# Output-projection tail ahead of the router: PSUM banks of the last half-projections and warm-up matmuls, and scratch placement of the residual sum-of-squares

A Trainium2 kernel in raw Bass, reviewed for correctness before it was run.

## The reference

~~~python
import jax, jax.numpy as jnp
from jax import lax
import numpy as np
D_MODEL = 1024
BATCH = 1
SEQ = 256
DEPTH = 1
EPS = 1e-6
ROPE_THETA = 500000.0
Q_BLOCK = 128
MLA_HEADS = 8
MLA_Q_LORA = 256
MLA_KV_LORA = 128
MLA_NOPE = 64
MLA_ROPE = 32
MLA_V = 64
DSA_HEADS = 8
DSA_HEAD_DIM = 64
DSA_ROT = DSA_HEAD_DIM // 4
IDX_HEADS = 8
IDX_DIM = 64
IDX_ROT = IDX_DIM // 4
TOPK_MAX = 256
N_EXPERTS = 32
TOP_K = 4
D_FF = 1024
SWIGLU_LIMIT = 7.0
SWIGLU_ALPHA = 1.702
EXPERT_BLOCK = 256
IN_SPLITS = (MLA_Q_LORA, MLA_KV_LORA, MLA_ROPE,
             DSA_HEADS * DSA_HEAD_DIM, DSA_HEAD_DIM, DSA_HEAD_DIM,
             IDX_HEADS * IDX_DIM, IDX_DIM, IDX_HEADS,
             D_MODEL, D_MODEL)
D_IN = 256 + 128 + 32 + 512 + 64 + 64 + 512 + 64 + 8 + D_MODEL + D_MODEL
kernel_name = 'hybrid_mla_dsa_gated_moe_block'
def rms_norm(x, g):
    xf = x.astype(jnp.float32)
    y = xf * lax.rsqrt(jnp.mean(xf * xf, axis=-1, keepdims=True) + EPS)
    return (y * g.astype(jnp.float32)).astype(x.dtype)
def rope_partial(x, pos, rot_dim):
    half = rot_dim // 2
    inv_freq = ROPE_THETA ** (-jnp.arange(half, dtype=jnp.float32) / half)
    ang = pos.astype(jnp.float32)[:, :, None, None] * inv_freq
    cos, sin = jnp.cos(ang), jnp.sin(ang)
    x1 = x[..., :half].astype(jnp.float32)
    x2 = x[..., half:rot_dim].astype(jnp.float32)
    rot = jnp.concatenate([x1 * cos - x2 * sin, x2 * cos + x1 * sin], axis=-1).astype(x.dtype)
    return jnp.concatenate([rot, x[..., rot_dim:]], axis=-1)
def split_cols(z, sizes):
    outs, off = [], 0
    for s in sizes:
        outs.append(z[..., off:off + s])
        off += s
    return outs
def to_blocks(a, nb):
    return a.reshape(a.shape[0], nb, Q_BLOCK, *a.shape[2:]).swapaxes(0, 1)
def from_blocks(o):
    nb, b = o.shape[0], o.shape[1]
    return o.swapaxes(0, 1).reshape(b, nb * Q_BLOCK, -1)
def mla_branch(c_q, c_kv, k_pe, pos, q_norm_g, w_uq, kv_norm_g, w_ukv):
    B, S, _ = c_q.shape
    nb = S // Q_BLOCK
    q = (rms_norm(c_q, q_norm_g) @ w_uq).reshape(B, S, MLA_HEADS, MLA_NOPE + MLA_ROPE)
    q_nope = q[..., :MLA_NOPE]
    q_pe = rope_partial(q[..., MLA_NOPE:], pos, MLA_ROPE)
    kv = (rms_norm(c_kv, kv_norm_g) @ w_ukv).reshape(B, S, MLA_HEADS, MLA_NOPE + MLA_V)
    k_nope, v = kv[..., :MLA_NOPE], kv[..., MLA_NOPE:]
    k_rot = rope_partial(k_pe[:, :, None, :], pos, MLA_ROPE)[:, :, 0]
    key_pos = jnp.arange(S)
    scale = (MLA_NOPE + MLA_ROPE) ** -0.5
    def attend_block(args):
        i, qn, qp = args
        s = (jnp.einsum('bqhd,bkhd->bhqk', qn, k_nope)
             + jnp.einsum('bqhr,bkr->bhqk', qp, k_rot)).astype(jnp.float32) * scale
        q_pos = i * Q_BLOCK + jnp.arange(Q_BLOCK)
        s = jnp.where(key_pos[None, :] <= q_pos[:, None], s, -jnp.inf)
        p = jax.nn.softmax(s, axis=-1).astype(v.dtype)
        return jnp.einsum('bhqk,bkhd->bqhd', p, v)
    out = lax.map(attend_block, (jnp.arange(nb), to_blocks(q_nope, nb), to_blocks(q_pe, nb)))
    return from_blocks(out)
def dsa_branch(q, k, v, q_idx, k_idx, w_idx, pos):
    B, S, _ = q.shape
    nb = S // Q_BLOCK
    topk = min(TOPK_MAX, S // 4)
    q = rope_partial(q.reshape(B, S, DSA_HEADS, DSA_HEAD_DIM), pos, DSA_ROT)
    k = rope_partial(k[:, :, None, :], pos, DSA_ROT)[:, :, 0]
    q_idx = rope_partial(q_idx.reshape(B, S, IDX_HEADS, IDX_DIM), pos, IDX_ROT)
    k_idx = rope_partial(k_idx[:, :, None, :], pos, IDX_ROT)[:, :, 0]
    w_idx = w_idx.astype(jnp.float32) * IDX_HEADS ** -0.5
    key_pos = jnp.arange(S)
    gather_rows = jax.vmap(lambda table, idx: table[idx])
    def attend_block(args):
        i, qb, qib, wib = args
        q_pos = i * Q_BLOCK + jnp.arange(Q_BLOCK)
        causal = key_pos[None, :] <= q_pos[:, None]
        rel = jax.nn.relu(jnp.einsum('bqhd,bkd->bqhk', qib, k_idx).astype(jnp.float32) * IDX_DIM ** -0.5)
        score = jnp.einsum('bqh,bqhk->bqk', wib, rel)
        score = jnp.where(causal[None], score, -jnp.inf)
        _, sel = lax.top_k(score, topk)
        valid = sel <= q_pos[None, :, None]
        k_sel = gather_rows(k, sel)
        v_sel = gather_rows(v, sel)
        s = jnp.einsum('bqhd,bqkd->bhqk', qb, k_sel).astype(jnp.float32) * DSA_HEAD_DIM ** -0.5
        s = jnp.where(valid[:, None], s, -jnp.inf)
        p = jax.nn.softmax(s, axis=-1).astype(v.dtype)
        return jnp.einsum('bhqk,bqkd->bqhd', p, v_sel)
    out = lax.map(attend_block, (jnp.arange(nb), to_blocks(q, nb), to_blocks(q_idx, nb), to_blocks(w_idx, nb)))
    return from_blocks(out)
def moe_ffn(h, router_w, router_b, w_gu, b_gu, w_d, b_d):
    B, S, D = h.shape
    t = h.reshape(B * S, D)
    n_tok = t.shape[0]
    n_assign = n_tok * TOP_K
    n_blk = -(-n_assign // EXPERT_BLOCK) + N_EXPERTS
    logits = (t @ router_w + router_b).astype(jnp.float32)
    top_logit, top_e = lax.top_k(logits, TOP_K)
    gate = jax.nn.softmax(top_logit, axis=-1)
    flat_e = top_e.reshape(-1)
    order = jnp.argsort(flat_e)
    e_sorted = flat_e[order]
    tok_sorted = order // TOP_K
    gate_sorted = gate.reshape(-1)[order]
    counts = jnp.bincount(flat_e, length=N_EXPERTS)
    padded = (counts + EXPERT_BLOCK - 1) // EXPERT_BLOCK * EXPERT_BLOCK
    pad_end = jnp.cumsum(padded)
    pad_start = pad_end - padded
    sort_start = jnp.cumsum(counts) - counts
    dest = pad_start[e_sorted] + jnp.arange(n_assign) - sort_start[e_sorted]
    xbuf = jnp.zeros((n_blk * EXPERT_BLOCK, D), t.dtype).at[dest].set(t[tok_sorted])
    blk_e = jnp.minimum(jnp.searchsorted(pad_end, jnp.arange(n_blk) * EXPERT_BLOCK, side='right'), N_EXPERTS - 1)
    def expert_block(args):
        xb, e = args
        gu = xb @ w_gu[e] + b_gu[e]
        glu = jnp.minimum(gu[:, :D_FF], SWIGLU_LIMIT)
        lin = jnp.clip(gu[:, D_FF:], -SWIGLU_LIMIT, SWIGLU_LIMIT)
        act = glu * jax.nn.sigmoid(SWIGLU_ALPHA * glu) * (lin + 1.0)
        return act @ w_d[e] + b_d[e]
    ybuf = lax.map(expert_block, (xbuf.reshape(n_blk, EXPERT_BLOCK, D), blk_e))
    y = ybuf.reshape(-1, D)[dest] * gate_sorted[:, None].astype(t.dtype)
    out = jax.ops.segment_sum(y, tok_sorted, num_segments=n_tok)
    return out.reshape(B, S, D)
def setup_inputs(seed: int = 0) -> dict:
    key = jax.random.key(seed)
    ks = jax.random.split(key, 20)
    f32 = jnp.float32
    L = DEPTH
    def nrm(k, shape, scale):
        return jax.random.normal(k, shape, f32) * scale
    def gain(k, shape):
        return 1.0 + 0.1 * jax.random.normal(k, shape, f32)
    return {
        'x': nrm(ks[0], (BATCH, SEQ, D_MODEL), 1.0),
        'positions': jnp.tile(jnp.arange(SEQ, dtype=jnp.int32)[None, :], (BATCH, 1)),
        'attn_norm_g': gain(ks[1], (L, D_MODEL)),
        'w_in': nrm(ks[2], (L, D_MODEL, D_IN), D_MODEL ** -0.5),
        'mla_q_norm_g': gain(ks[3], (L, MLA_Q_LORA)),
        'mla_w_uq': nrm(ks[4], (L, MLA_Q_LORA, MLA_HEADS * (MLA_NOPE + MLA_ROPE)), MLA_Q_LORA ** -0.5),
        'mla_kv_norm_g': gain(ks[5], (L, MLA_KV_LORA)),
        'mla_w_ukv': nrm(ks[6], (L, MLA_KV_LORA, MLA_HEADS * (MLA_NOPE + MLA_V)), MLA_KV_LORA ** -0.5),
        'w_branch_mla': nrm(ks[7], (L, MLA_HEADS * MLA_V, D_MODEL), (MLA_HEADS * MLA_V) ** -0.5),
        'w_branch_dsa': nrm(ks[8], (L, DSA_HEADS * DSA_HEAD_DIM, D_MODEL), (DSA_HEADS * DSA_HEAD_DIM) ** -0.5),
        'w_out': nrm(ks[9], (L, D_MODEL, D_MODEL), D_MODEL ** -0.5),
        'ffn_norm_g': gain(ks[10], (L, D_MODEL)),
        'router_w': nrm(ks[11], (L, D_MODEL, N_EXPERTS), D_MODEL ** -0.5),
        'router_b': nrm(ks[12], (L, N_EXPERTS), 0.01),
        'w_gate_up': nrm(ks[13], (L, N_EXPERTS, D_MODEL, 2 * D_FF), D_MODEL ** -0.5),
        'b_gate_up': nrm(ks[14], (L, N_EXPERTS, 2 * D_FF), 0.02),
        'w_down': nrm(ks[15], (L, N_EXPERTS, D_FF, D_MODEL), D_FF ** -0.5),
        'b_down': nrm(ks[16], (L, N_EXPERTS, D_MODEL), 0.02),
        'final_norm_g': gain(ks[17], (D_MODEL,)),
    }
def reference(x, positions, attn_norm_g, w_in, mla_q_norm_g, mla_w_uq, mla_kv_norm_g, mla_w_ukv,
              w_branch_mla, w_branch_dsa, w_out, ffn_norm_g, router_w, router_b,
              w_gate_up, b_gate_up, w_down, b_down, final_norm_g):
    for l in range(DEPTH):
        h = rms_norm(x, attn_norm_g[l])
        z = h @ w_in[l]
        (c_q, c_kv, k_pe, q_b, k_b, v_b, q_idx, k_idx, w_idx, gate_a, gate_b) = split_cols(z, IN_SPLITS)
        y_a = mla_branch(c_q, c_kv, k_pe, positions, mla_q_norm_g[l], mla_w_uq[l], mla_kv_norm_g[l], mla_w_ukv[l])
        y_b = dsa_branch(q_b, k_b, v_b, q_idx, k_idx, w_idx, positions)
        merged = (jax.nn.sigmoid(gate_a) * (y_a @ w_branch_mla[l])
                  + jax.nn.sigmoid(gate_b) * (y_b @ w_branch_dsa[l]))
        x = x + merged @ w_out[l]
        x = x + moe_ffn(rms_norm(x, ffn_norm_g[l]), router_w[l], router_b[l],
                        w_gate_up[l], b_gate_up[l], w_down[l], b_down[l])
    return rms_norm(x, final_norm_g)
_drawn_inputs = setup_inputs
def setup_inputs(seed=0):
    import zlib
    import numpy as np
    out = dict(_drawn_inputs(seed))
    spreads = {}
    factors = {'b_gate_up': 5.161, 'b_down': 5.973}
    for name, (base, spread) in spreads.items():
        noise = np.random.default_rng([zlib.crc32(name.encode()), seed]).standard_normal(out[name].shape)
        drawn = base * np.exp(spread * noise) if base else spread * noise
        out[name] = __import__('jax').numpy.asarray(drawn.astype(out[name].dtype))
    for name, factor in factors.items():
        out[name] = (out[name] * factor).astype(out[name].dtype)
    return out
~~~

## The kernel before

This version failed with a data race:

~~~text
RaceCondition: Single-core race (core 0)
WRITE(sq) without proper synchronization with prior op WRITE(sq) which is Activation instruction #120, but this WRITE is only synchronized with Activation instructions through #119.
Prior Instruction I-2102 : ACT Activation wait:S[x1_ok]>=1 out=[dt.float32@sq_set:[[1024, 128], [1, 512]], dt.float32@stat_set+7:[[16, 128], [1, 1]]] in=[dt.float32@x_res_set:[[2048, 128], [1, 512]], 0, 0.03125, 0] func=ActivationFunctionType.Square  update:S[f_sq]++1
Current Instruction I-2104 : ACT Activation wait:S[x1_ok]>=2 out=[dt.float32@sq_set:[[1024, 128], [1, 512]], dt.float32@stat_set+9:[[16, 128], [1, 1]]] in=[dt.float32@x_res_set+1024:[[2048, 128], [1, 512]], 0, 0.03125, 0] func=ActivationFunctionType.Square  update:S[f_sq]++1
~~~

Parts that the change does not touch are left out, as marked.

~~~python
from contextlib import ExitStack
import numpy as np
import concourse.bass as bass
from concourse import mybir
ALU = mybir.AluOpType
ACT = mybir.ActivationFunctionType
AXX = mybir.AxisListType.X
F32 = mybir.dt.float32
F32R = mybir.dt.float32r
I32 = mybir.dt.int32
P = 128
TOKENS, D = 256, 1024
TT = TOKENS // P
EPS = 1e-6
THETA = 500000.0
NEG = -1.0e30
REMOVED = -3.0e38
ABSENT = 3.0e38
HEADS = 8
Q_LORA, KV_LORA, NOPE, ROPE, V_DIM = 256, 128, 64, 32, 64
QK = NOPE + ROPE
HD, ROT = 64, 16
TOPK = min(256, TOKENS // 4)
GATES_AT = Q_LORA + KV_LORA + ROPE + 2 * HEADS * HD + 3 * HD + HEADS
D_IN = GATES_AT + 2 * D
C_QB = Q_LORA + KV_LORA + ROPE
C_KB = C_QB + HEADS * HD
C_QI = C_KB + 2 * HD
C_KI = C_QI + HEADS * HD
EXPERTS, EXP_K, FF = 32, 4, 1024
LIMIT, ALPHA = 7.0, 1.702
SLOTS = 64
CHUNKS = TOKENS // SLOTS
TABLE = EXPERTS * (CHUNKS + 1)
KC = D // P
BLK = 512
UNIT = KC * BLK
HALF = BLK // 2
RING = 6
FRONT_UNITS = 13
GU_UNITS, DN_UNITS = 4, 2
UNITS = GU_UNITS + DN_UNITS
SLOTS_W = 2 * UNITS
HALVED = (0, 1, 4, 5)
PARTS = {7: 2, 8: 2, 9: 4, 10: 4, 11: 4}
ORDER = (6, 7, 1, 8, 2, 3, 4, 9, 10, 5, 0, 11)
Z_UNITS = [[(C_QI, 512)], [(C_KB, 128), (C_KI, HD + HEADS)], [(C_QB, 512)], [(0, C_QB)]]
BATCHES = [(0, (0, 1, 2, 3)), (0, (4, 5, 6, 7)),
           (1, (0, 1)), (1, (2, 3)), (1, (4, 5)), (1, (6, 7))]
PAIR_BATCHES = [(0, (0, 2, 4, 6)), (0, (1, 3, 5, 7)),
                (1, (0, 2)), (1, (1, 3)), (1, (4, 6)), (1, (5, 7))]
Z_FIRST = (slice(0, 2), slice(2, 4), slice(4, KC))
WARM = (2, 1, 2)
GATES_IDX = (2,)
GATES_ATT = (0, 1, 2, 3, 4, 5, 6, 7, 8, 9, 10)
GATES_FIRST = (6, 8, 10)
CONST = {"ident": P, "ones": P, "slot": P, "before": P, "causal": P, "invfreq": ROPE // 2}
CONST_AT = {}
for _name, _n in CONST.items():
    CONST_AT[_name] = sum(CONST[k] for k in CONST_AT)
KEPT = CONST_AT["before"]
# ... lines 62 to 73 left out
def build(nc, x, positions, attn_norm_g, w_in, mla_q_norm_g, mla_w_uq, mla_kv_norm_g, mla_w_ukv,
# ... lines 75 to 78 left out
    with ctx:
        def sb(name, shape, dt=F32, scope=ctx):
            return scope.enter_context(nc.sbuf_tensor(name, shape, dt))
        def sem(name):
            return ctx.enter_context(nc.semaphore(name))
# ... lines 84 to 166 left out
        B = [ctx.enter_context(nc.psum_tensor(f"bank{i}", [P, BLK], F32)) for i in range(8)]
        ZB, TB, SB, VB = B[0:2], B[2:4], B[4:6], B[6:8]
        TURN = TB + SB
        IDX_BANKS = (SB, TB, SB)
        ACC, GU, PREP, DN = B[0:4], B[4:6], B[6], B[7]
        def const(name, rows=P):
            a = CONST_AT[name]
            if a < KEPT:
# ... lines 175 to 184 left out
        SMALL = 16 * 7
# ... lines 186 to 319 left out
        U_UP, U_G, U_BR, U_WO = 4, 5, 9, 11
# ... lines 321 to 323 left out
        EXTRA = [16 if s in (1, U_UP % RING) else 0 for s in range(RING)]
        LAST_OUT = (U_WO + 1) % RING
# ... lines 326 to 339 left out
        FRONT_LOADS = [len([n for n in range(FRONT_UNITS) if n % RING == s]) for s in range(SLOTS_W)]
# ... lines 341 to 368 left out
        def _(sp):
            sp.dma_start(xs[:, 0, :], x[0, 0:P, :]).then_inc(x_in[0], 16)
            def load_front(n):
                if n >= RING:
# ... lines 373 to 396 left out
                else:
                    for q in range(2):
                        sp.dma_start(last_out[:, q], w_out_v[:, :, BLK + q * HALF:BLK + (q + 1) * HALF]).then_inc(done, 16)
            def load_gate_up(e, u, slot):
                sp.dma_start(raw[:, slot, :], w_gu_v[e, u // 2, :, u % 2 * UNIT:(u % 2 + 1) * UNIT]).then_inc(raw_in[slot], 16)
            def load_down(e, u, slot):
                sp.dma_start(raw[:, slot, :], w_dn_v[e, u]).then_inc(raw_in[slot], 16)
            load_front(0)
            sp.dma_start(xs[:, 1, :], x[0, P:2 * P, :]).then_inc(x_in[1], 16)
            sp.dma_start(cst[:, P:KEPT], consts[:, P:KEPT]).then_inc(rest_in, 16)
            load_front(1)
# ... lines 408 to 512 left out
            for n in range(2):
                at = slice(n * BLK, (n + 1) * BLK)
                sp.wait_ge(o_ok, n + 1)
                sp.dma_start(out[0, 0:P, at], xs[:, 0, at]).then_inc(out_done, 16)
            sp.wait_ge(o_ok, 3)
            sp.dma_start(out[0, P:2 * P, 0:BLK], xs[:, 1, 0:BLK]).then_inc(out_done, 16)
            sp.wait_ge(out_done, 16 * 2 * TT)
        @block.tensor
        def _(pe):
            def gemm(o, lhs, rhs, n, start=True):
                for c in range(n):
                    mm = pe.matmul(o, lhs(c), rhs(c), start=start and c == 0, stop=c == n - 1)
# ... lines 525 to 571 left out
            def scores(b):
                t, heads = BATCHES[b]
                w = P * (t + 1)
                for m, h in enumerate(heads):
                    mm = pe.matmul(SB[b % 2][:, m * w:(m + 1) * w], qmT[:, h, t * P:(t + 1) * P], kmT[:, h, 0:w],
                                   start=True, stop=True)
                mm.then_inc(s_ps, 1)
            def pair_scores(b, banks, signal):
                t = PAIR_BATCHES[b][0]
                w, n = P * (t + 1), len(PAIR_BATCHES[b][1])
                for m in range(n):
                    for k in range(2):
                        h = PAIR_BATCHES[b + k][1][m]
                        rows = slice(HD * k, HD * k + HD)
                        mm = pe.matmul(banks[k][:, m * w:(m + 1) * w], qT[rows, h // 2, t * P:(t + 1) * P], kT[rows, 0:w],
                                       start=True, stop=True)
                        if m == n - 1:
                            mm.then_inc(signal, 1)
# ... lines 590 to 650 left out
            for t in range(TT):
                at = slice(t * P, (t + 1) * P)
                if t:
                    pe.wait_ge(up_a, 2)
# ... lines 655 to 723 left out
                    gate_block()
                if 0 < b < 7:
                    values(b - 1)
                elif b in (8, 10):
                    pair_values(b - 2)
                if b in GATES_ATT and b not in GATES_FIRST:
                    gate_block()
                turn_probs(b)
            def branch(i, mc):
                o = (mlaT, dsaT)[i]
                return gemm(SB[mc % 2][:, i * TOKENS:(i + 1) * TOKENS],
                            lambda c: br_w[i][:, c, mc * P:(mc + 1) * P], lambda c: o[:, c, :], 4)
            landed_front(pe, U_BR)
            pe.wait_ge(pv_ok, 2)
            pe.wait_ge(s_mx, 12)
            branch(0, 0)
            pair_values(10)
            branch(0, 1)
            landed_front(pe, U_BR + 1)
            pe.wait_ge(pv_ok, 4)
            for mc in range(KC):
                if mc >= 2:
                    pe.wait_ge(br_ok, 2 * (mc - 1) - 1)
                    branch(0, mc)
                branch(1, mc).then_inc(br_ps, 1)
            landed_front(pe, U_WO)
            landed_front(pe, U_WO + 1)
            pe.wait_ge(g_ok, 16)
            pe.wait_ge(pT_ok, 12)
            def project(t, n, chunks=range(KC)):
                for c in chunks:
                    if t == 0 and n == 0:
                        pe.wait_ge(br_ok, 2 * (c + 1))
                    w = unit3(U_WO)[:, c, :] if n == 0 else last_out[:, :, c, :]
                    mm = pe.matmul(B[2 * t + n][:, :], mT[:, c, t * P:(t + 1) * P], w, start=c == 0, stop=c == KC - 1)
                if KC - 1 in chunks:
                    mm.then_inc(wo_ps, 1)
            def project_last(q, chunks=range(KC)):
                for c in chunks:
                    mm = pe.matmul(B[3][:, q * HALF:(q + 1) * HALF], mT[:, c, P:2 * P], last_out[:, q, c, :],
                                   start=c == 0, stop=c == KC - 1)
                if KC - 1 in chunks:
                    mm.then_inc(wo_ps, 1)
            def turn_x1(t, chunks, bank, ready):
                pe.wait_ge(x1_ok, ready)
                for k, c in enumerate(chunks):
                    tr = turned(bank[:, k * P:(k + 1) * P], xs[:, t, c * P:(c + 1) * P])
                tr.then_inc(x1T_ps, 1)
            def logits(t, chunks=range(KC)):
                for c in chunks:
                    mm = pe.matmul(B[t][:, 0:EXPERTS], x1T[:, c, t * P:(t + 1) * P], rw[:, c, :], start=c == 0, stop=c == KC - 1)
                if KC - 1 in chunks:
                    mm.then_inc(lg_ps, 1)
            def stay_warm(n):
                for _ in range(n):
                    pe.matmul(B[2][:, 0:P], const("ones"), ident, start=True, stop=True)
            project(0, 0)
            project(1, 0)
            project(0, 1, range(4))
            turn_x1(0, range(4), B[4], 1)
            turn_x1(1, range(4), B[6], 2)
            project(0, 1, range(4, 8))
            project_last(0, range(4))
            turn_x1(0, range(4, 8), B[5], 3)
            pe.wait_ge(x1T_ok, 1)
            pe.wait_ge(rw_ok, 1)
            logits(0, range(4))
            project_last(0, range(4, 8))
            pe.wait_ge(x1T_ok, 3)
            logits(0, range(4, 8))
            project_last(1, range(4))
            turn_x1(1, range(4, 6), B[7], 4)
            project_last(1, range(4, 8))
            logits(1, range(4))
            pe.wait_ge(cst2_in, 16)
            pe.wait_ge(sel_ok, 1)
            pe.matmul(B[4][:, 0:EXPERTS], const("before"), sel[:, 0, :], start=True, stop=True).then_inc(pos_ps, 1)
            turn_x1(1, range(6, 8), B[5], 5)
            pe.wait_ge(x1T_last, 1)
            logits(1, range(4, 6))
            stay_warm(WARM[0])
            pe.wait_ge(x1T_ok, 4)
            logits(1, range(6, 8))
            def gather_first(t):
                for q, bank in enumerate((PREP, B[0])):
                    for half in range(2):
                        at = half * BLK + q * HALF
                        mm = pe.matmul(bank[half * SLOTS:(half + 1) * SLOTS, 0:HALF], onehot[:, t, :],
                                       xs[:, t, at:at + HALF], start=t == 0, stop=t == TT - 1)
                    if t == TT - 1:
                        mm.then_inc((gath_half, gath_ps)[q], 1)
            pe.wait_ge(hot_first, 1)
            gather_first(0)
            stay_warm(WARM[1])
            ones, before = const("ones"), const("before")
            pe.wait_ge(sel_ok, TT)
            pe.matmul(B[7][:, 0:EXPERTS], ones, sel[:, 0, :], start=True, stop=False)
            pe.matmul(B[7][:, 0:EXPERTS], before, sel[:, 1, :], start=False, stop=True).then_inc(pos_ps, 1)
            for t in range(TT):
                mm = pe.matmul(B[4][:, 0:EXPERTS], ones, sel[:, t, :], start=t == 0, stop=t == TT - 1)
            mm.then_inc(tot_ps, 1)
            def gather():
                for t in range(TT):
                    for half in range(2):
                        mm = pe.matmul(PREP[half * SLOTS:(half + 1) * SLOTS, :], onehot[:, t, :],
                                       xs[:, t, half * BLK:(half + 1) * BLK], start=t == 0, stop=t == TT - 1)
                mm.then_inc(gath_ps, 1)
            def turn_tokens(i):
# ... lines 832 to 848 left out
            def start_sums():
                pe.wait_ge(gT_ok, 1)
                pe.wait_ge(bd_in, 16 * 5)
                for t in range(TT):
                    for n in range(2):
                        rows = slice((2 * t + n) * EXPERTS, (2 * t + n + 1) * EXPERTS)
                        mm = pe.matmul(ACC[2 * t + n][:, :], gateT[rows, t * P:(t + 1) * P], bd[rows, n * BLK:(n + 1) * BLK],
                                       start=True, stop=True)
                mm.then_inc(sums_ok, 1)
            def turn_scatter(i):
# ... lines 859 to 862 left out
            def scatter(i):
                pe.wait_ge(sc_ok, i + 1)
                pe.wait_ge(dn_ev, i + 1)
                for t in range(TT):
                    for half in range(2):
                        rows = slice(half * SLOTS, (half + 1) * SLOTS)
                        mm = pe.matmul(ACC[2 * t + half][:, :], scat[rows, t * P:(t + 1) * P], ev[rows, :],
                                       start=False, stop=True, skip_group_check=True)
                    mm.then_inc(scat_ps, 1)
            def gate_up(j, odd, u, parted=False):
# ... lines 873 to 919 left out
            def last_down(j, u, chunks):
# ... lines 921 to 924 left out
                for c in chunks:
                    landed_part(pe, j, place, c)
                    for q, bank in enumerate(GU):
                        for half in range(2):
                            at = c * D + half * BLK + q * HALF
                            mm = pe.matmul(bank[half * SLOTS:(half + 1) * SLOTS, 0:HALF], xT[:, c, u, :], w[:, at:at + HALF],
                                           start=u == 0 and c == 0, stop=u == DN_UNITS - 1 and c == 3)
                        if u == DN_UNITS - 1 and c == 3 and q == 0:
# ... lines 933 to 935 left out
            def last_scatter(i):
                pe.wait_ge(sc_ok, i + 1)
                for q in range(2):
                    pe.wait_ge(dn_ev, i + (q + 1))
                    for t in range(TT):
                        for half in range(2):
                            rows = slice(half * SLOTS, (half + 1) * SLOTS)
                            mm = pe.matmul(ACC[2 * t + half][:, q * HALF:(q + 1) * HALF], scat[rows, t * P:(t + 1) * P],
                                           ev[rows, q * HALF:(q + 1) * HALF], start=False, stop=True, skip_group_check=True)
                        if q == 1:
                            mm.then_inc(scat_ps, 1)
# ... lines 947 to 993 left out
            items = 2 * pairs
            gate_up(pairs - 1, 1, 0, True)
            turn_scatter(items - 3)
            gate_up(pairs - 1, 1, 1, True)
            scatter(items - 3)
            gate_up(pairs - 1, 1, 2, True)
            gate_up(pairs - 1, 1, 3, True)
            down(pairs - 1, 0, 0, True, range(2))
            turn(items - 1)
            down(pairs - 1, 0, 0, True, range(2, 4))
            down(pairs - 1, 0, 1, True)
            turn_scatter(items - 2)
            last_down(pairs - 1, 0, range(2))
# ... lines 1007 to 1013 left out
        def _(act):
# ... lines 1015 to 1019 left out
            for t in range(TT):
                act.wait_ge(x_in[t], 16)
                step(act.activation(sgT[:, 0:2, :, :].rearrange("p c a t -> p (c a t)"),
                                    xs[:, t, :], ACT.Square, accum_out=stat[:, t:t + 1]))
                act.copy(stat[:, 6:7], stat[:, t:t + 1]).then_inc(x_sq, 1)
                if t == 0:
# ... lines 1026 to 1032 left out
            def z_evac(n):
                w = sum(c for _, c in Z_UNITS[n])
                for t in range(TT):
                    act.wait_ge(z_ps, 2 * n + t + 1)
                    if n == 0:
                        act.wait_ge(x_rs, t + 1)
                    act.activation(z_out[n](t), ZB[t][:, 0:w], ACT.Copy, scale=stat[:, t:t + 1]).then_inc(z_ok, 1)
            z_evac(0)
            act.wait_ge(ang_ok, 1)
# ... lines 1042 to 1056 left out
            for b in range(6):
                act.wait_ge(idx_ps, b + 1)
                if b >= 2:
                    act.wait_ge(idx_ac, b - 1)
                act.activation(prob[:, b % 2, :], IDX_BANKS[b // 2][b % 2][:, :], ACT.Relu, scale=HD ** -0.5).then_inc(idx_rl, 1)
                if b - 1 in GATES_IDX:
                    gate_evac()
# ... lines 1064 to 1068 left out
            for t in range(TT):
                step(act.activation(probT[:, 0, 0:Q_LORA], z_ml[:, t, 0:Q_LORA],
                                    ACT.Square, accum_out=stat[:, 7 + t:8 + t]))
                step(act.activation(probT[:, 0, 0:KV_LORA], z_ml[:, t, Q_LORA:Q_LORA + KV_LORA],
                                    ACT.Square, accum_out=stat[:, 9 + t:10 + t]))
            act.copy(stat[:, 6:7], stat[:, 10:11]).then_inc(c_sq, 1)
            act.wait_ge(c_ms, 1)
# ... lines 1076 to 1080 left out
            for t in range(TT):
                act.wait_ge(up_ps, 2 * t + 1)
                q_flat = q_ml[:, t, :, :].rearrange("p h d -> p (h d)")
                act.activation(q_flat[:, 0:BLK], SB[0][:, :], ACT.Copy, scale=stat[:, 11 + t:12 + t]).then_inc(up_a, 1)
                act.activation(q_flat[:, BLK:768], SB[1][:, 0:256], ACT.Copy, scale=stat[:, 11 + t:12 + t]).then_inc(up_a, 1)
                act.wait_ge(up_ps, 2 * t + 2)
                for j in range(2):
                    src = VB[j][:, :].rearrange("p (h d) -> p h d", h=4)
                    act.activation(k_ml[:, t, 4 * j:4 * j + 4, 0:NOPE], src[:, :, 0:NOPE], ACT.Copy,
                                   scale=stat[:, 13 + t:14 + t]).then_inc(up_a, 1)
            gate_evac()
            for j in range(4):
# ... lines 1093 to 1096 left out
                t, heads = (BATCHES + PAIR_BATCHES)[b]
                w = P * (t + 1)
                act.wait_ge(s_mx, b + 1)
                for m in range(len(heads)):
                    ex = act.activation(prob[:, b % 2, m * w:(m + 1) * w], prob[:, b % 2, m * w:(m + 1) * w], ACT.Exp,
                                        bias=mx[:, b % 2, m:m + 1], accum_out=den[:, b % 2, m:m + 1])
                ex.then_inc(p_ex, 1)
            def out_of(b):
                if b % 6 in (1, 5):
                    act.wait_ge(pv_ps, b + 1)
                    t = BATCHES[b % 6][0]
                    to = mlaT if b < 6 else dsaT
                    act.copy(to[:, :, t * P:(t + 1) * P], VB[t][:, :].rearrange("p (j q) -> p j q", j=4)).then_inc(pv_ok, 1)
            exps(0)
            for b in range(12):
                if b < 11:
                    exps(b + 1)
                if b in GATES_FIRST:
                    gate_evac()
                if b:
                    out_of(b - 1)
                if b in GATES_ATT and b not in GATES_FIRST:
                    gate_evac()
                act.wait_ge(pT_ps, b + 1)
                act.copy(probT[:, b % 2, :], TB[b % 2][:, :]).then_inc(pT_ok, 1)
            out_of(11)
            for mc in range(0, KC, 2):
                act.wait_ge(sg_ok, KC + mc + 2)
                act.activation(sgT[:, mc:mc + 2, :, :], sgT[:, mc:mc + 2, :, :], ACT.Sigmoid).then_inc(sig_ok, 1)
            def x1T_out(j, t, c0, n, bank):
                act.wait_ge(x1T_ps, j)
                act.copy(x1T[:, c0:c0 + n, t * P:(t + 1) * P], bank[:, 0:n * P].rearrange("p (c t) -> p c t", c=n)).then_inc(x1T_ok, 1)
            def x1_root(t):
                act.wait_ge(f_ms, t + 1)
                act.wait_ge(f_sq, (3, 5)[t])
                act.activation(stat[:, 4 + t:5 + t], stat[:, (8, 11)[t]:(9, 12)[t]], ACT.Sqrt, bias=stat[:, 2 + t:3 + t]).then_inc(f_rt, 1)
            def x1_square(t, n, ready, to, start=None, width=BLK):
                act.wait_ge(x1_ok, ready)
                at = slice(n * BLK, n * BLK + width) if start is None else slice(start, start + width)
                act.activation(sq[:, at], xs[:, t, at], ACT.Square, scale=D ** -0.5,
                               accum_out=stat[:, to:to + 1]).then_inc(f_sq, 1)
            x1_square(0, 0, 1, 7)
            x1_square(1, 0, 2, 9)
            x1T_out(1, 0, 0, 4, B[4])
            x1T_out(2, 1, 0, 4, B[6])
            x1_square(0, 1, 3, 8)
            x1T_out(3, 0, 4, 4, B[5])
            x1_root(0)
            x1_square(1, 1, 4, 10, BLK, HALF)
            x1_square(1, 1, 5, 11, BLK + HALF, HALF)
            x1_root(1)
            x1T_out(5, 1, 6, 2, B[5])
            for t in range(TT):
                act.wait_ge(lg_mx, t + 1)
                act.activation(r_b[:, t, :], lg[:, t, :], ACT.Exp, bias=r_s[:, t, 0:1]).then_inc(lg_ex, 1)
            def tokens_out(i):
                act.wait_ge(gath_ps, i + 1)
                act.copy(ev[:, :], PREP[:, :]).then_inc(gath_ev, 1)
            act.wait_ge(gath_half, 1)
            act.copy(ev[:, 0:HALF], PREP[:, 0:HALF])
            act.wait_ge(gath_ps, 1)
            act.copy(ev[:, HALF:BLK], B[0][:, 0:HALF]).then_inc(gath_ev, 1)
            act.wait_ge(gT_ps, 1)
            act.copy(gateT[:, 0:TOKENS], B[3][:, 0:TOKENS]).then_inc(gT_ok, 1)
            act.wait_ge(n_ok, 1)
            items = act.value_load(n_items[0:1, 0:1], min_val=EXPERTS - 2, max_val=EXPERTS * CHUNKS - 2) + 2
            def scatter_out(i):
                act.wait_ge(sc_ps, i + 1)
                act.copy(scat, PREP[:, 0:TOKENS]).then_inc(sc_ok, 1)
            def glu_out(i):
                act.wait_ge(glu_ps, i + 1)
                if not isinstance(i, int) or i > 0:
                    act.wait_ge(act_ok, i)
                act.copy(ev_gu[:, 0, :], GU[0][:, :]).then_inc(glu_ev, 1)
            def sigmoid(i):
                act.wait_ge(glu_ok, i + 1)
                act.activation(sig, glu, ACT.Sigmoid, scale=ALPHA).then_inc(sig2_ok, 1)
            def down_out(down_done):
                act.wait_ge(used, down_done)
# ... lines 1176 to 1193 left out
            scatter_out(items - 2)
            step(act.activation(stat[:, 15:16], const("ones")[:, 0:1], ACT.Sqrt))
            scatter_out(items - 1)
            act.wait_ge(half_ps, 1)
            act.copy(ev[:, 0:HALF], GU[0][:, 0:HALF]).then_inc(dn_ev, 1)
            act.wait_ge(used, UNITS * items)
            act.copy(ev[:, HALF:BLK], GU[1][:, 0:HALF]).then_inc(dn_ev, 1)
            def squared(t, n):
                act.activation(raw[:, ORDER[10 + n], t * BLK:(t + 1) * BLK], ACC[2 * t + n][:, :], ACT.Square,
                               scale=D ** -0.5, accum_out=stat[:, 7 + 2 * t + n:8 + 2 * t + n]).then_inc(y_sq, 1)
            def y_root(t, n):
                act.wait_ge(y_half, t + 1)
# ... lines 1206 to 1218 left out
            act.wait_ge(fin_r, 2)
            act.activation(xs[:, 1, BLK:D], xs[:, 1, BLK:D], ACT.Copy, scale=stat[:, 1:2]).then_inc(o_act, 1)
            act.wait_ge(o_act, 1)
            act.dma_start(out[0, P:2 * P, BLK:D], xs[:, 1, BLK:D]).then_inc(out_done, 16)
        @block.vector
        def _(dve):
# ... lines 1225 to 1245 left out
            def x_rstd(t):
# ... lines 1247 to 1250 left out
                dve.wait_ge(x_rs, t + 1)
                dve.tensor_scalar(diag[:, t, :], ident, stat[:, t:t + 1], None, ALU.mult).then_inc(diag_ok, 1)
            dve.wait_ge(cst_in, 16)
            hidden(0)
# ... lines 1255 to 1259 left out
            for t in range(TT):
                dve.tensor_scalar(ang[:, 1, t, :], const("invfreq"), pos_f[:, t:t + 1], None, ALU.mult)
                last = dve.tensor_scalar(ang[:, 0, t, :], const("invfreq"), pos_f[:, t:t + 1], None, ALU.mult)
            step(last)
            magic = float(1.5 * 2 ** 23)
# ... lines 1265 to 1273 left out
            step(dve.tensor_scalar(ang[:, 0], ang[:, 0], float(np.pi / 2), None, ALU.add))
            dve.tensor_scalar(ang[:], ang[:], 3.1415925, -3.1415925, ALU.min, ALU.max).then_inc(ang_ok, 1)
            x_rstd(1)
            dve.wait_ge(rstd_ps, 1)
# ... lines 1278 to 1306 left out
            for t in range(TT):
                last = dve.tensor_tensor(score[:, t, t * P:(t + 1) * P], score[:, t, t * P:(t + 1) * P], const("causal"), ALU.add)
            step(last)
            def topk():
                for t in range(TT):
# ... lines 1312 to 1329 left out
                    step(dve.tensor_scalar(allow[:, t, 0:w], over, -1.0, -NEG, ALU.add, ALU.mult))
                    step(dve.tensor_tensor(allow[:, t, t * P:(t + 1) * P], allow[:, t, t * P:(t + 1) * P], const("causal"), ALU.add))
                    yield
            dve.wait_ge(c_sq, 1)
# ... lines 1334 to 1358 left out
            def masked(b):
                t, heads = (BATCHES + PAIR_BATCHES)[b]
                w, n = P * (t + 1), len(heads)
                scale = (QK if b < 6 else HD) ** -0.5
                src = SB[b % 2][:, :].rearrange("p (h k) -> p h k", h=n)
                pr = prob[:, b % 2, :].rearrange("p (h k) -> p h k", h=n)
# ... lines 1365 to 1367 left out
                if b >= 6:
                    mask = allow[:, t, 0:w].unsqueeze(1).to_broadcast([P, n, w])
                    step(dve.scalar_tensor_tensor(out=pr, in0=src, scalar=scale, in1=mask, op0=ALU.mult, op1=ALU.add))
                else:
                    if t:
                        dve.tensor_scalar(pr[:, :, 0:P], src[:, :, 0:P], scale, None, ALU.mult)
                    mask = const("causal").unsqueeze(1).to_broadcast([P, n, P])
                    step(dve.scalar_tensor_tensor(out=pr[:, :, t * P:w], in0=src[:, :, t * P:w], scalar=scale, in1=mask,
                                                  op0=ALU.mult, op1=ALU.add))
                step(dve.tensor_reduce(mx[:, b % 2, 0:n], pr, AXX, ALU.max))
# ... lines 1378 to 1392 left out
                normalised(b)
                next(parts, None)
            for mc in range(KC):
                dve.wait_ge(br_ps, mc + 1)
                dve.wait_ge(sig_ok, mc // 2 + 1)
                sg = sgT[:, mc, :, :].rearrange("p a t -> p (a t)")
                dve.tensor_tensor(sg, sg, SB[mc % 2][:, :], ALU.mult).then_inc(br_ok, 1)
                dve.wait_ge(br_ok, 2 * mc + 1)
                dve.tensor_tensor(mT[:, mc, :], sg[:, 0:TOKENS], sg[:, TOKENS:2 * TOKENS], ALU.add).then_inc(br_ok, 1)
            dve.wait_ge(router_in, 16 * (KC + 1))
            dve.tensor_tensor(rw[:, :, :], rw[:, :, :], g_ffn[:, :].unsqueeze(2).to_broadcast([P, KC, EXPERTS]),
                              ALU.mult).then_inc(rw_ok, 1)
            def residual(t, at, done, bank):
                dve.wait_ge(wo_ps, done)
                dve.tensor_tensor(xs[:, t, at], xs[:, t, at], bank, ALU.add).then_inc(x1_ok, 1)
            def root(t):
                dve.wait_ge(f_rt, t + 1)
                step(dve.reciprocal(stat[:, t:t + 1], stat[:, 4 + t:5 + t]))
            def route(t):
                dve.wait_ge(lg_ps, t + 1)
                step(dve.scalar_tensor_tensor(out=lg[:, t, :], in0=B[t][:, 0:EXPERTS],
                                              scalar=stat[:, t:t + 1], in1=rb[:, :], op0=ALU.mult, op1=ALU.add))
                step(dve.max(top8[:, t, :], lg[:, t, :]))
                step(dve.memset(top8[:, t, EXP_K:8], ABSENT))
                dve.tensor_scalar(r_s[:, t, 0:1], top8[:, t, 0:1], -1.0, None, ALU.mult).then_inc(lg_mx, 1)
                step(dve.match_replace(r_a[:, t, :], top8[:, t, :], lg[:, t, :], REMOVED))
                dve.tensor_scalar(sel[:, t, :], r_a[:, t, :], REMOVED, None, ALU.is_equal).then_inc(sel_ok, 1)
            residual(0, slice(0, BLK), 1, B[0][:, :])
            residual(1, slice(0, BLK), 2, B[2][:, :])
            dve.wait_ge(f_sq, 1)
            dve.tensor_scalar(stat[:, 2:3], stat[:, 7:8], EPS, None, ALU.add).then_inc(f_ms, 1)
            residual(0, slice(BLK, D), 3, B[1][:, :])
            root(0)
            residual(1, slice(BLK, BLK + HALF), 4, B[3][:, 0:HALF])
            route(0)
            dve.wait_ge(x1T_ps, 4)
            dve.tensor_copy(x1T[:, 4:6, P:2 * P], B[7][:, 0:2 * P].rearrange("p (c t) -> p c t", c=2)).then_inc(x1T_last, 1)
            dve.wait_ge(f_sq, 4)
            dve.tensor_scalar(stat[:, 3:4], stat[:, 9:10], stat[:, 10:11], EPS, ALU.add, ALU.add).then_inc(f_ms, 1)
            residual(1, slice(BLK + HALF, D), 5, B[3][:, HALF:BLK])
            def positions_of(c, ts=slice(0, TT)):
                return dve.tensor_scalar(posc[:, ts, c * EXPERTS:(c + 1) * EXPERTS], pm[:, ts, :], -1.0 - SLOTS * c, None, ALU.add)
            def pick_tile(i, t):
                return dve.tensor_scalar(onehot[:, t, :], const("slot")[:, 0:SLOTS], posc[:, t, bass.ds(i, 1)],
                                         stat[:, t:t + 1], ALU.is_equal, ALU.mult)
            def pick_tokens(i):
                for t in range(TT):
                    hot = pick_tile(i, t)
                hot.then_inc(hot_ok, 1)
            def first_tokens(t, counts, picked):
                dve.wait_ge(pos_ps, t + 1)
                step(dve.scalar_tensor_tensor(out=pm[:, t, :], in0=counts[:, 0:EXPERTS], scalar=1.0, in1=sel[:, t, :],
                                              op0=ALU.add, op1=ALU.mult))
                step(positions_of(0, slice(t, t + 1)))
                pick_tile(0, t).then_inc(picked, 1)
            root(1)
            first_tokens(0, B[4], hot_first)
            route(1)
            first_tokens(1, B[7], hot_ok)
            def weigh_tokens(i):
                for t in range(TT):
                    gd = dve.tensor_scalar(gated[:, t, :], const("slot"), posc[:, t, bass.ds(i, 1)],
                                           gates[:, t, bass.ds(i, 1)], ALU.is_equal, ALU.mult)
                gd.then_inc(gated_ok, 1)
            dve.wait_ge(lg_ex, TT)
            step(dve.tensor_tensor(r_b[:, :, :], r_b[:, :, :], sel[:, :, :], ALU.mult))
            step(dve.tensor_reduce(r_s[:, :, 2:3], r_b[:, :, :], AXX, ALU.add))
            step(dve.reciprocal(r_s[:, :, 3:4], r_s[:, :, 2:3]))
            dve.tensor_tensor(gate[:, :, :], r_b[:, :, :], r_s[:, :, 3:4].to_broadcast([P, TT, EXPERTS]), ALU.mult).then_inc(gate_ok, 1)
            dve.wait_ge(gate_ok, 1)
            dve.tensor_copy(gates[:, :, :].rearrange("p t (c e) -> p t c e", e=EXPERTS),
                            gate[:, :, :].unsqueeze(2).to_broadcast([P, TT, CHUNKS + 1, EXPERTS])).then_inc(gates_ok, 1)
            dve.wait_ge(gates_ok, 1)
            dve.wait_ge(tot_ps, 1)
            step(dve.tensor_reduce(r_s[:, 0, 0:1], B[4][:, 0:EXPERTS], AXX, ALU.max))
            dve.wait_ge(bd_in, 16 * 5)
            for k, (bank, done, ok) in enumerate(((PREP, xT_half_ps, xT_half), (DN, xT_ps, xT_ok))):
                dve.wait_ge(done, 1)
                dve.tensor_tensor(xT[:, 2 * k:2 * k + 2, :, :], bank[:, 0:HALF].rearrange("p (c h s) -> p c h s", c=2, h=2),
                                  g_tok[:, :, 2 * k:2 * k + 2].rearrange("p h c -> p c h").unsqueeze(3)
                                  .to_broadcast([P, 2, 2, SLOTS]), ALU.mult).then_inc(ok, 1)
# ... lines 1474 to 1492 left out
            def activate(i, last=False):
# ... lines 1494 to 1507 left out
                if first:
                    add_bias(1)
                dve.tensor_scalar(glu, glu, LIMIT, None, ALU.min).then_inc(glu_ok, 1)
                if not first and not last:
                    tokens_in(i + 1)
                if not first:
                    add_bias(1)
                dve.tensor_scalar(lin, lin, LIMIT, -LIMIT, ALU.min, ALU.max).then_inc(lin_ok, 1)
                dve.wait_ge(glu_ok, i + 1)
                dve.wait_ge(lin_ok, i + 1)
# ... lines 1518 to 1533 left out
            for t in range(TT):
                for n in range(2):
                    at = slice(n * BLK, (n + 1) * BLK)
                    dve.tensor_tensor(ACC[2 * t + n][:, :], ACC[2 * t + n][:, :], xs[:, t, at], ALU.add).then_inc(x1_in, 1)
            weigh_tokens(0)
            activate(1)
# ... lines 1540 to 1547 left out
            weigh_tokens(items - 2)
            activate(items - 1, last=True)
            last_product(items - 1)
            dve.wait_ge(scat_ps, 2 * items - 2)
            weigh_tokens(items - 1)
            dve.wait_ge(final_in, 32)
            def with_gain(t, n):
                at = slice(n * BLK, (n + 1) * BLK)
                dve.tensor_tensor(xs[:, t, at], ACC[2 * t + n][:, :], final_g[:, at], ALU.mult).then_inc(yg_ok, 1)
            def first_half(t, n):
                dve.wait_ge(y_sq, 2 * t + 1)
# ... lines 1559 to 1568 left out
            def weighted(n):
                at = slice(n * BLK, (n + 1) * BLK)
                dve.scalar_tensor_tensor(out=xs[:, 0, at], in0=ACC[n][:, :], scalar=stat[:, 0:1], in1=final_g[:, at],
                                         op0=ALU.mult, op1=ALU.mult).then_inc(o_ok, 1)
            weighted(0)
# ... lines 1574 to 1576 left out
            dve.wait_ge(yg_ok, 2)
            dve.tensor_scalar(xs[:, 1, 0:BLK], xs[:, 1, 0:BLK], stat[:, 1:2], None, ALU.mult).then_inc(o_ok, 1)
        @block.gpsimd
        def _(pool):
# ... lines 1581 to 1616 left out
_INS = ['x', 'positions', 'attn_norm_g', 'w_in', 'mla_q_norm_g', 'mla_w_uq', 'mla_kv_norm_g', 'mla_w_ukv',
        'w_branch_mla', 'w_branch_dsa', 'w_out', 'ffn_norm_g', 'router_w', 'router_b',
        'w_gate_up', 'b_gate_up', 'w_down', 'b_down', 'final_norm_g']
def kernel(**inputs):
# ... lines 1621 to 1624 left out
    for name in _INS + ['consts']:
        a = constants() if name == 'consts' else np.ascontiguousarray(inputs[name])
        arrays[f"in_{name}"] = a
        args.append(nc.dram_tensor(f"in_{name}", a.shape, mybir.dt.from_np(a.dtype), kind="ExternalInput").ap())
    args.append(nc.dram_tensor("out_y", (1, TOKENS, D), F32, kind="ExternalOutput").ap())
# ... lines 1630 to 1633 left out
~~~

## The change

The last output-projection tile is computed in two halves, so that the residual add, the sum of squares and the transposes of the first half can start while the tensor engine works on the second. Each half now gets a bank of its own (B[3], then B[2]), and the warm-up matmuls move to B[3]. The throw-away output of the five Square activations is spread over the 1024 columns of `sq`. Where a region is used a second time, a wait on `f_sq` orders the later write after the earlier one.

~~~diff
--- before.py
+++ after.py
@@ -759,9 +759,9 @@
                 if KC - 1 in chunks:
                     mm.then_inc(wo_ps, 1)
             def project_last(q, chunks=range(KC)):
                 for c in chunks:
-                    mm = pe.matmul(B[3][:, q * HALF:(q + 1) * HALF], mT[:, c, P:2 * P], last_out[:, q, c, :],
+                    mm = pe.matmul(B[3 - q][:, 0:HALF], mT[:, c, P:2 * P], last_out[:, q, c, :],
                                    start=c == 0, stop=c == KC - 1)
                 if KC - 1 in chunks:
                     mm.then_inc(wo_ps, 1)
             def turn_x1(t, chunks, bank, ready):
@@ -775,9 +775,9 @@
                 if KC - 1 in chunks:
                     mm.then_inc(lg_ps, 1)
             def stay_warm(n):
                 for _ in range(n):
-                    pe.matmul(B[2][:, 0:P], const("ones"), ident, start=True, stop=True)
+                    pe.matmul(B[3][:, 0:P], const("ones"), ident, start=True, stop=True)
             project(0, 0)
             project(1, 0)
             project(0, 1, range(4))
             turn_x1(0, range(4), B[4], 1)
@@ -1132,9 +1132,12 @@
                 act.activation(stat[:, 4 + t:5 + t], stat[:, (8, 11)[t]:(9, 12)[t]], ACT.Sqrt, bias=stat[:, 2 + t:3 + t]).then_inc(f_rt, 1)
             def x1_square(t, n, ready, to, start=None, width=BLK):
                 act.wait_ge(x1_ok, ready)
                 at = slice(n * BLK, n * BLK + width) if start is None else slice(start, start + width)
-                act.activation(sq[:, at], xs[:, t, at], ACT.Square, scale=D ** -0.5,
+                dump = (0, BLK, 0, BLK, BLK + HALF)[ready - 1]
+                if ready > 2:
+                    act.wait_ge(f_sq, min(ready - 2, 2))
+                act.activation(sq[:, dump:dump + width], xs[:, t, at], ACT.Square, scale=D ** -0.5,
                                accum_out=stat[:, to:to + 1]).then_inc(f_sq, 1)
             x1_square(0, 0, 1, 7)
             x1_square(1, 0, 2, 9)
             x1T_out(1, 0, 0, 4, B[4])
@@ -1428,9 +1431,9 @@
             dve.wait_ge(x1T_ps, 4)
             dve.tensor_copy(x1T[:, 4:6, P:2 * P], B[7][:, 0:2 * P].rearrange("p (c t) -> p c t", c=2)).then_inc(x1T_last, 1)
             dve.wait_ge(f_sq, 4)
             dve.tensor_scalar(stat[:, 3:4], stat[:, 9:10], stat[:, 10:11], EPS, ALU.add, ALU.add).then_inc(f_ms, 1)
-            residual(1, slice(BLK + HALF, D), 5, B[3][:, HALF:BLK])
+            residual(1, slice(BLK + HALF, D), 5, B[2][:, 0:HALF])
             def positions_of(c, ts=slice(0, TT)):
                 return dve.tensor_scalar(posc[:, ts, c * EXPERTS:(c + 1) * EXPERTS], pm[:, ts, :], -1.0 - SLOTS * c, None, ALU.add)
             def pick_tile(i, t):
                 return dve.tensor_scalar(onehot[:, t, :], const("slot")[:, 0:SLOTS], posc[:, t, bass.ds(i, 1)],
~~~

## The check

The check is the build for the chip, then a run in the instruction-level simulator with its race detector on. The run must end, and the outputs must be finite and agree with the reference within bounds. The ways it can end:

A. it passes
B. a data race: two accesses to the same memory (SBUF, PSUM or DRAM) that nothing orders, a PSUM bank conflict among them
C. a semaphore race: a wait that different increments can meet, or an increment or clear that is not ordered with a wait and can change what the wait sees
D. deadlock or hang: instructions wait on each other for ever, whether the build finds the cycle, the simulator stops, or the run times out
E. NaN or inf turns up in an output or on the way
F. wrong values: finite, but they differ from the reference by more than the check allows
G. a read of memory that was never written or still holds another tile's data, or an access out of bounds
H. the build refuses the kernel: no space, an operand or instruction that the hardware rules do not allow, or a check of the builder such as low-precision accumulation
I. the chip stops the program with an error

## The review, before the run

**The reported race, `sq` on ScalarE.** The dump table is `(0, BLK, 0, BLK, BLK + HALF)[ready - 1]`.
- Squares 1 and 2 write columns 0:512 and 512:1024, which are disjoint.
- Square 3 writes 0:512 again and waits `f_sq >= 1`, so square 1 has completed.
- Square 4 writes 512:768 and square 5 writes 768:1024. Both wait `f_sq >= 2`, which covers square 2, and they do not overlap each other.
- In the visible code `f_sq` is raised only by these five activations, in ScalarE order, so each value has one meaning. Each self-wait names an earlier instruction of the same queue and cannot block.
- Widths match the inputs (512, 512, 512, 256, 256) and `sq` has 1024 columns.

**Sums.** Token tile 0 uses `stat` 7 and 8. Tile 1 uses 9, 10 and 11. The `f_ms` steps wait `f_sq` 1 and 4, and the roots wait 3 and 5. All terms are present and ordered.

**B[2].** `project(1, 0)` fills it and `residual(1, slice(0, BLK), 2, B[2])` reads it. PE passes `turn_x1(1, range(4), B[6], 2)`, which waits `x1_ok >= 2`, before `project_last(1)` writes B[2]. The second half raises `wo_ps` to 5, and the new `residual(..., 5, B[2][:, 0:HALF])` waits for 5. The visible next writer is `start_sums`, long after PE's `x1_ok >= 5` wait.

**B[3].** `project_last(0)` raises `wo_ps` to 4 and the fourth residual reads B[3]. PE meanwhile writes B[2], so the earlier overlap of a DVE read and a PE write in one bank is gone. The Trainium skill's "PSUM — Partial Sum Buffer" page says such an overlap errs even on disjoint columns. `stay_warm(WARM[0])` writes B[3] after `turn_x1(1, range(6, 8), B[5], 5)`, hence after the fourth residual.

**Other banks.**
- B[0] and B[1]: the logits follow `x1_ok` 1 and 3. `gather_first(0)` follows `hot_first`, which follows `route(0)`.
- B[4]: the position counts follow `x1T_ok >= 3`; the totals follow `hot_first`.
- B[5]: reused after `x1T_ok >= 3`.
- B[6]: the gather follows `x1T_ok >= 3`.
- B[7]: the counts follow `x1T_last`.
- Accumulation: the logits and gather groups left open have no foreign `start=True` in their bank in the visible code. The two gather halves lie in separate quadrants.

**Deadlock.** The chain closes:
- Residual 3 needs `f_sq` 1.
- `root(0)` needs the third square and `f_ms` 1; it does not need residual 4.
- Residual 4 lets PE turn chunks 4:6 into B[7]. PE then finishes `wo_ps` 5 before it waits for `sel_ok` 1 or `x1_ok` 5.
- `x1T_ok` reaches 4 through turns 1, 2, 3 and 5, while DVE evacuates turn 4. The waits of 1, 3 and 4 agree with that.

**Numerics and initialisation.** Every column read has been written, and dump placement does not affect the sums. `stay_warm` results are never used.

**Least trusted place.** `stay_warm` serves every `WARM` entry, and `WARM` has a third entry whose call is not shown. B[3] also carries the transposed gates that ScalarE copies with `act.copy(gateT[:, 0:TOKENS], B[3][:, 0:TOKENS])`. If the third warm-up follows those transposes before `gT_ok` is awaited, the move from B[2] creates a PSUM race or overwrites the gates. The natural place is the wait for the gathered tokens, ahead of the gate turn, where B[3] is idle. `start_sums` itself waits `gT_ok`.

A smaller doubt is whether the omitted weight loads that reuse `last_out` wait for all five `wo_ps` counts. The change leaves those counts alone, but the earlier run stopped before it could test them.

Chances: A 0.61, B 0.25, C 0.02, D 0.03, E 0.01, F 0.05, G 0.01, H 0.01, I 0.01.

Forecast: A

## The result

The version passed the check. It also gave the right result on a Trainium2 chip.

## Why

**The race in the earlier run.** The tool named the pair: I-2102 waits `x1_ok` for 1 and writes `sq` from column 0. I-2104 waits for 2 and writes the same 512 columns. These are the first two `x1_square` calls, whose output slice used to be the input slice, 0:512 for both. ScalarE program order did not count as an order between them. The new table `dump = (0, BLK, 0, BLK, BLK + HALF)[ready - 1]` sends the second call to 512:1024, so the pair no longer shares a byte. Leaving its entry at 0 would have kept the reported pair.

**The three later squares.** They reuse `sq`, so they need an order rather than a place.
- Square 3 overwrites square 1 and waits `f_sq >= 1`.
- Squares 4 and 5 overwrite the two halves of square 2 and wait `f_sq >= 2`.

At the new places the visible code already gave these orders. `dve.wait_ge(f_sq, 1)` stands before the third residual, whose `x1_ok` square 3 awaits. `x1_root(0)`, with `act.wait_ge(f_sq, (3, 5)[t])`, stands on ScalarE before square 4. The new waits state the order at the point of use; a version without them was not run.

**Banks of the two halves.** Before the change, PE could write the second half of B[3] while the fourth residual read the first. PE issues `project_last(1, range(4))` before the wait inside `turn_x1(1, range(4, 6), B[7], 4)`. By the PSUM Partial Sum Buffer page of the Trainium skill, disjoint columns do not help there, because an access conflicts per bank and 32-partition quadrant. Now `B[3 - q][:, 0:HALF]` gives q = 1 to B[2]. Its earlier content was read by residual 2, and PE has waited `x1_ok >= 2`, then 3, before that write.

The reader moved with the writer: `residual(1, slice(BLK + HALF, D), 5, B[2][:, 0:HALF])` still waits for five `wo_ps`. Had it stayed on `B[3][:, HALF:BLK]`, it would have read columns that `project_last` no longer writes, so the residual would have been wrong (not run).

**Warm-up matmuls.** `stay_warm(WARM[0])` writes B[3] after the wait for `x1_ok >= 5`, and the last visible read before it is residual 4. `WARM[1]` follows `hot_first`, which is later still. At both places B[2] would also have been free, since residual 5 is then complete; the move is not forced by these two calls.

**Counts.** `wo_ps` still rises five times and `x1_ok` five times. `f_sq` rises five times, in ScalarE order, against waits of 1 to 5. The new waits name values raised by earlier ScalarE instructions, so they cannot block for ever.

**Not settled.** The earlier run stopped at the `sq` pair, so it does not show whether the B[3] overlap would have been reported next. The two halves of the change were not run apart. Any call that uses the third `WARM` entry is in lines left out; the pass is the only evidence for it.

## On a chip

A PSUM collision on the chip depends on whether two engines reach one bank and quadrant at the same time, as the skill's page on PSUM says, so a run can be clean by timing alone. Here the waits in the code keep the B[2] and B[3] accesses from the projections to the second warm-up apart, and the chip run gave the right result.

## The review in hindsight

The forecast was right. The deciding step was "Squares 1 and 2 write columns 0:512 and 512:1024, which are disjoint", checked against the pair in the tool message. The trace of `x1_ok` values between each bank's last reader and next writer then closed the bank move.

The largest doubt, 0.25 on a data race, rested mainly on the third `WARM` call in lines left out. The passing run shows no fault there, and the visible text could not have closed it.

One step was left untaken. The review credited the new `f_sq` waits with the order of squares 3 to 5. `act.wait_ge(f_sq, (3, 5)[t])` in `x1_root(0)` already holds squares 4 and 5 back, and `dve.wait_ge(f_sq, 1)` before the third residual holds square 3. Seeing this would have shown that the new columns of squares 2 and 3 were the essential edit for `sq`. Square 3 had to move as well, because its old columns 512:1024 are now those of square 2, and the wait for `f_sq` 1 does not cover square 2.

## What to carry to other kernels

A scratch output of ScalarE that nobody reads still needs an order between overlapping writes: two consecutive ScalarE activations into the same columns were reported as a race. Give such dumps disjoint columns, or a wait on the earlier write's semaphore before the columns are used again. When a PSUM result moves to another bank, move its reader with it, and find the wait that puts the new bank's last reader before the first matmul there. Splitting a bank by columns does not separate a TensorE write from a VectorE read; the skill counts a conflict per bank and quadrant.
